# A change to a kernel

A Trainium2 kernel in raw Bass. Each change is traced through the code before it is run; then its result is given, and at the end why.

## The inputs

From the reference program:

~~~python
D_MODEL = 1024
BATCH = 1
SEQ = 256
DEPTH = 2
CHUNK = 64
N_HEADS = 8
N_KV_HEADS = 2
HEAD_DIM = 64
ATTN_WIDTH = N_HEADS * HEAD_DIM
ROPE_DIM = HEAD_DIM // 4
ROPE_THETA = 500000.0
N_IDX_HEADS = 4
IDX_DIM = 64
TOPK_MAX = 256
Q_BLOCK = 128
SGU_CHUNK = 128
SGU_GROUPS = 8
SGU_WIDTH = D_MODEL - ATTN_WIDTH
SGU_GROUP_DIM = SGU_WIDTH // SGU_GROUPS
D_FF = -(-(8 * D_MODEL) // (3 * 256)) * 256
PLE_DIM = 256
ALPHA = (2 * DEPTH) ** 0.25
BETA = (8 * DEPTH) ** -0.25
LN_EPS = 1e-5
Q_COLS = N_HEADS * HEAD_DIM
KV_COLS = N_KV_HEADS * HEAD_DIM
IQ_COLS = N_IDX_HEADS * IDX_DIM
IK_COLS = IDX_DIM
IW_COLS = N_IDX_HEADS
IN_SPLITS = (Q_COLS, KV_COLS, KV_COLS, IQ_COLS, IK_COLS, IW_COLS, SGU_WIDTH, SGU_WIDTH)
IN_COLS = Q_COLS + 2 * KV_COLS + IQ_COLS + IK_COLS + IW_COLS + 2 * SGU_WIDTH
ROPE_THETA_2 = 10000.0
NORM_EPS = 1e-6
NEG_INF = -1e30
D_FF_2 = 4 * D_MODEL
MAX_POS_OFFSET = 4096
MLA_HEADS = 8
MLA_Q_RANK = 384
MLA_KV_RANK = 256
MLA_NOPE = 64
MLA_ROPE = 32
def setup_inputs(seed=0):
    out = dict(first_inputs(seed))
    for name, value in second_inputs(seed + 1).items():
        if name != "x":
            out[name + "_2"] = value
    return out
def setup_inputs(seed=0):
    import zlib
    import numpy as np
    out = dict(_drawn_inputs(seed))
    spreads = {}
    factors = {'sgu_b': 8.0,
     'sgu_ln_g': 8.0,
     'sgu_ln_b': 8.0,
     'norm_mix_2': 3.071,
     'mla_q_lat_norm_2': 8.0,
     'mla_kv_lat_norm_2': 5.66,
     'mla_q_norm_2': 8.0,
     'mla_k_norm_2': 8.0,
     'dil_q_norm_2': 8.0,
     'dil_k_norm_2': 8.0,
     'diff_q_norm_2': 8.0,
     'diff_k_norm_2': 8.0,
     'diff_lambda_2': 8.0,
     'diff_subln_2': 5.016,
     'moba_q_norm_2': 8.0,
     'moba_k_norm_2': 8.0}
    for name, (base, spread) in spreads.items():
        noise = np.random.default_rng([zlib.crc32(name.encode()), seed]).standard_normal(out[name].shape)
        drawn = base * np.exp(spread * noise) if base else spread * noise
        out[name] = __import__('jax').numpy.asarray(drawn.astype(out[name].dtype))
    for name, factor in factors.items():
        out[name] = (out[name] * factor).astype(out[name].dtype)
    return out
~~~

## The kernel

This version passes the check below. Parts that the changes do not touch are left out, as marked.

~~~python
import math
from contextlib import ExitStack
import numpy as np
import concourse.bass as bass
from concourse import mybir
F32 = mybir.dt.float32
BF16 = mybir.dt.bfloat16
I32 = mybir.dt.int32
ALU = mybir.AluOpType
ACT = mybir.ActivationFunctionType
X_ = mybir.AxisListType.X
F32R = mybir.dt.float32r
S, D = 256, 1024
SLOT = 2048
NBUF = 9
# ... lines 16 to 18 left out
LAM = 0.8 - 0.6 * math.exp(-0.3)
# ... lines 20 to 28 left out
def plan():
    out = []
    def all_rows(name, i, k, *cuts):
        for cols in cuts:
            out.append((name, i, (0, k), cols if isinstance(cols, list) else [cols]))
# ... lines 34 to 37 left out
    for i in range(2):
        all_rows("w_in", i, 1024, (0, 364), (364, 728), (728, 1092), (1092, 1604), (1604, 2116))
        all_rows("w_o", i, 1024, *halves)
        all_rows("w_ple", i, 256, *halves)
        all_rows("w_ple_gate", i, 1024, *halves)
        for c in range(12):
            if c < 11:
                all_rows("w_ffn_in", i, 1024, [(c * 256, c * 256 + 256), (DFF + c * 256, DFF + c * 256 + 256)])
            if 1 <= c <= 8:
                ada(*ADA[i * 8 + c - 1])
            if c:
                out.append(("w_ffn_out", i, (c * 256 - 256, c * 256), [(0, 1024)]))
# ... lines 50 to 66 stand in the diff
                all_rows("mlp_w1_2", i, 1024, (c * 512, c * 512 + 512))
            if i == 0 and c < 8:
                ada(*ADA[16 + c])
# ... lines 70 to 85 left out
    def up(self, kind, *keys):
        return self._signal(kind, keys, 1)
# ... lines 88 to 96 left out
    def at(self, kind, key):
        if (kind, key) not in self.value:
            return self.sems.get(kind), 1
        return self.sems[kind], self.value[kind, key]
# ... lines 101 to 109 left out
    def up(self):
        self.n += 1
        return self.events.up(self.kind, self.n)
    def at(self):
        return self.events.at(self.kind, self.n)
class Waits:
    def __init__(self, eng):
        self.eng, self.past = eng, {}
    def wait_ge(self, sem, value):
        if self.past.get(id(sem), 0) < value:
            self.eng.wait_ge(sem, value)
            self.past[id(sem)] = value
def program(nc, W, xd, xTd, pTd, posd, pos2d, colvd, cstd, cstbd, vecd, sgwd, smalld, out):
    with ExitStack() as ctx:
        def sb(name, shape, dt=F32):
            return ctx.enter_context(nc.sbuf_tensor(name, shape, dt))
        def sem(name):
            return ctx.enter_context(nc.semaphore(name))
        with nc.sbuf_tensor("RAW", [128, NBUF, SLOT], F32) as RAW:
            pass
        WB = sb("WB", [128, NBUF, SLOT], F32R)
        X = sb("X", [128, 2, 1024])
        XTH = sb("XTH", [128, 8, 256], F32R)
        XTL = sb("XTL", [128, 8, 256], F32R)
        MIX = sb("MIX", [128, 2, 1024])
        H = sb("H", [128, 2, 3072])
        GB = sb("GB", [128, 2, 1024])
# ... lines 137 to 139 left out
        E = sb("E", [128, 2, 1024])
        PET = sb("PET", [128, 2, 768])
        SCR = sb("SCR", [128, 1024])
# ... lines 143 to 148 stand in the diff
        cst = sb("cst", [128, C_END])
        cstb = sb("cstb", [128, 7 * 128], BF16)
        selb = sb("selb", [128, 2, 256], BF16)
# ... lines 152 to 156 left out
        trig = SQ[:, 0:320].rearrange("p (n t f) -> p n t f", n=4, t=2)
# ... lines 158 to 161 left out
        with nc.sbuf_tensor("T", [128, 16, 256], F32) as T:
            pass
        HTH = sb("HTH", [128, 8, 256], F32R)
        HTL = sb("HTL", [128, 8, 256], F32R)
        banks = [ctx.enter_context(nc.psum_tensor(f"ps{i}", [128, 512], F32)) for i in range(8)]
# ... lines 167 to 171 left out
        GBT = GB[:, :, :].rearrange("p t n -> p (t n)").rearrange("p (k n) -> p k n", k=8)
# ... lines 173 to 175 left out
        KD = MIX[:, :, 0:384].rearrange("p t (a b d) -> p t a b d", a=3, b=2)
        MQ = H[:, :, 2304:3072]
        MK = GB[:, :, 0:768]
# ... lines 179 to 195 left out
        def do(part, *args):
            order.append((part, args))
        free = [(b, []) for b in range(8)]
# ... lines 199 to 282 left out
        def linear(name, lhs, after, evac, touter=False, mid=None, guard=None, pad=(0, 0)):
            its = chunk_items(name)
            w, kts = its[0]["w"], its[-1]["a"] + its[-1]["n"]
            g = uid()
            ps = [take(), None]
            def slot(it, t):
                b, fr = ps[t]
                do("mm", it, t, lhs, [(b, 0, w, (g, t) if it is its[-1] else None)], it is its[0], it is its[-1],
                   after[t] if it is its[0] else [], fr if it is its[0] else [], pad[t] if it is its[0] else 0)
                if t:
                    used(it)
            if touter:
                assert len(its) <= cur["pairs"]
                advance()
                for t in range(2):
                    if t:
                        while guard is not None and not guard():
                            yield
                        if mid:
                            mid()
                        ps[1] = take()
                    for it in its:
                        slot(it, t)
                        if t and it is its[0]:
                            advance(1)
                        if it is not its[-1]:
                            yield
                    evac(t, ps[t][0], ("mm", (g, t)))
                advance()
                flush()
                yield
                return
            ps[1] = take()
            for it in its:
                advance()
                for t in range(2):
                    slot(it, t)
                if it is not its[-1]:
                    yield
            for t in range(2):
                evac(t, ps[t][0], ("mm", (g, t)))
            flush()
            yield
        def linear2(name, lhs, after, evacs, mid, pad=(0, 0)):
# ... lines 327 to 329 left out
            ps = [[take(), None], [take(), None]]
            gs = uid(), uid()
# ... lines 332 to 362 left out
        def run(gen):
            for _ in gen:
                pass
        def partial(name, parts, ps, first, last, evac=None):
# ... lines 367 to 391 left out
            return ("mm", its[-1][0]["id"])
# ... lines 393 to 395 left out
        def turn(srcs, after, dst, rows=128, pad=0):
            outs = []
            for a in range(0, len(srcs), 4):
                part = srcs[a:a + 4]
                b, fr = take()
                g, eng = uid(), alt()
                do("turn", g, part, dst(a, len(part)), rows, b, eng, after, fr, 0 if a else pad)
# ... lines 403 to 405 left out
        def turn_halves(srcs, after, dh, dl, t, pad=0):
            outs = []
            for a in range(0, len(srcs), 4):
                part = srcs[a:a + 4]
                b, fr = take()
                g, n = uid(), len(part)
                do("halves", g, part, dh[:, a:a + n, tok(t)], dl[:, a:a + n, tok(t)], b, after, fr, 0 if a else pad)
                outs.append(("tl", g))
                give(b, outs[-1])
            return outs
        def to_XT(src, n, after, t, pad=0):
            return turn_halves([src[:, t, k * 128:k * 128 + 128] for k in range(n)], after, XTH, XTL, t, pad)
        def col(n):
            if cur["col"] + n > 256:
                cur["col"] = 0
            c = cur["col"]
            cur["col"] += n
# ... lines 423 to 428 stand in the diff
                yield
                if steps:
                    for f in steps.pop(0):
                        f()
                    yield
            for fs in steps:
# ... lines 435 to 440 stand in the diff
        e_free = [[], []]
        p_free = [[], []]
        def attention(units, scale, filler=None, steps=1, pads=(), first=0):
            n = len(units)
            def scores(u, pad):
                u["id"] = uid()
                u["pad"] = pad
                u["scale"] = scale
                u["ps"] = []
                offset = 0
                for segs in u["banks"]:
# ... lines 452 to 457 left out
                    u["ps"].append((b, fr, cols, segs))
                do("scores", u)
                nseg = sum(len(cols) for _, _, cols, _ in u["ps"])
                u["mx"] = col(nseg)
                if u["joint"]:
                    u["m1"] = col(1)
                    u["jsums"] = None
                u["nb"] = col(1 if u["joint"] else nseg)
                i = u["i"] = cur["buf"] % 2
                cur["buf"] += 1
                if u["joint"]:
                    u["jsums"] = col(nseg)
                u["e_free"] = e_free[i]
                do("soft", u)
# ... lines 472 to 481 stand in the diff
                              lambda a, c: PET[:, i, a * 128:(a + c) * 128].rearrange("p (n q) -> p n q", n=c), 128, pad)
                e_free[i] = [u["t"][-1]]
            def values(u):
# ... lines 485 to 487 left out
                ok["op"] = ("pv", u["id"])
# ... lines 489 to 492 left out
            for k in range(n + 2):
                if k < n:
                    if "bank" not in units[k]["ok"]:
                        units[k]["ok"]["bank"] = take()
                    scores(units[k], 0 if k else first)
                if 1 <= k <= n:
                    turns(units[k - 1], pads[k - 1] if k <= len(pads) else 2)
# ... lines 500 to 505 stand in the diff
            def done():
                g = uid()
                b = ok["bank"][0]
                do("normalise", g, b, dst, sums, col(nh), nh, dv, ok["op"])
# ... lines 510 to 515 left out
        xt_w = [[("xl0", t)] for t in range(2)]
# ... lines 517 to 523 left out
        gb_free = xt_w[0] + xt_w[1]
        sel_free, pt_free, mix_free, t_pe = [], [], [[], []], []
        def ln_tile(key, t, after, between=None):
# ... lines 527 to 555 left out
        def turn_T(srcs, after, base, t, rows=128, pad=0):
            return turn(srcs, after, lambda a, c: T[0:rows, base + a:base + a + c, tok(t)], rows, pad)
        for i in range(2):
# ... lines 559 to 585 left out
            fill = gelus()
# ... lines 587 to 621 left out
            SM = [col(8), col(8)]
            keys_, units = [], []
            for t in range(2):
# ... lines 625 to 629 left out
                for a in range(0, 4, per):
# ... lines 631 to 636 left out
                    units.append(dict(banks=[segs[0:per], segs[per:]], joint=False, diff=False, same=True,
                                      after=tw + [("sel", (i, t))], vafter=hw[0] + hw[1],
                                      sums=[SM[t][:, h:h + 1] for h in hh], outs=outs, ok=ok,
# ... lines 640 to 662 left out
            def out_start():
# ... lines 664 to 667 left out
                yield from linear("w_o", "x", mo, put_o(0), touter=True, guard=lambda: tail["go"], pad=(0, 3),
                                  mid=lambda: mo[1].extend(to_XT(MIX, 8, [keys_[1]["out"], sgo], 1, pad=3)))
            fill = chain(gating(), out_start())
# ... lines 671 to 673 left out
            t_pe = [keys_[1]["op"]]
            sel_free = [keys_[1]["op"]]
            run(linear("w_o", "x", mo, put_o(1), touter=True,
                       mid=lambda: x_n.__setitem__(0, ln_tile((i, 1, 0), 0, rw[0]))))
# ... lines 678 to 682 left out
            xt_w = xt_n
# ... lines 684 to 703 left out
            for c in range(12):
                if c < 11:
# ... lines 706 to 708 left out
                    gen = linear("w_ffn_in", "x", xt_w, put)
# ... lines 710 to 732 left out
            if i == 0:
                xt_w = [[], []]
                def mid_in():
                    xt_w[1][:] = to_XT(X, 8, x_w[1], 1)
            else:
                do("lambdas", col(2), list(scr["free"]))
                scr["free"] = [("lam_dot", 0)]
                xt_w, go = norm_mod(0, 0, gb_free)
# ... lines 741 to 755 left out
            t_pe = [partial("w_ffn_out", [part9, part_], acc4, False, True, last)]
            pt_free = list(t_pe)
# ... lines 758 to 760 left out
        def gain(layer, k, hf):
# ... lines 762 to 766 left out
            do("gain", g, layer, k, hf, b, mod_w[(layer, 3 * k + 2)], fr, list(vg_free[k]))
# ... lines 768 to 776 left out
        def put_H(name, c, a, b_, lst):
            def put(t, b, done):
                do("hin", (name, c, t), H[:, t, a:b_], b, b_ - a, done)
                lst[t].append(("hin", (name, c, t)))
                give(b, lst[t][-1])
            return put
        def qk_pair(key, x, nh, hd, hf, r0, cos, sin, w, after, sqt, box, out_):
            r = col(nh)
            def first():
                do("qk_sq", key, x, sqt[:, 0:nh * hd], nh, r, after + box["free"])
                do("rsqrt", ("qk", key), r, 1.0 / hd, 1e-6, ("qk_sum", key))
                box["free"] = [("qk_sum", key)]
            def second():
                do("qk_rope", key, x, nh, hd, hf, r0, cos, sin, w, r, list(scr["free"]))
                scr["free"] = [("qk", key)]
                out_.append(("qk", key))
                if w is None:
# ... lines 794 to 799 stand in the diff
            names = (("dil_q_norm_2", "dil_k_norm_2") if i == 0 else
                     ("diff_q_norm_2", "diff_k_norm_2", "moba_q_norm_2", "moba_k_norm_2"))
            do("tables", i, names, list(tb_free))
            table = {(n, t): [TB[:, n, t, j, :].rearrange("p (a f) -> p a f", a=2) for j in range(2)]
# ... lines 804 to 809 stand in the diff
                    def put(t, b, done):
                        do("lat", (c, t), MIX[:, t, a:b_], b, b_ - a, [done] + xt_w[t])
# ... lines 812 to 814 left out
                run(linear2("even_w_in_2", "x", xt_w, [put_lat(0, 0, 384), put_lat(1, 384, 672)], mid,
                            pad=(10, 0)))
                lnw = [[], []]
                for t in range(2):
                    for n_, (a, w_, nm) in enumerate(((0, 384, "mla_q_lat_norm_2"), (384, 256, "mla_kv_lat_norm_2"))):
                        ss = col(1)
                        do("lat_sq", (t, n_), MIX[:, t, a:a + w_], w_, ss, lw[t] + scr["free"])
                        scr["free"] = [("lat_sq", (t, n_))]
# ... lines 823 to 829 stand in the diff
                    run(linear("mla_w_uq_2", 0, ltw, put_H("mq", c, 2304 + c * 384, 2688 + c * 384, qw)))
                kw = [[], []]
# ... lines 832 to 835 left out
                run(linear("mla_w_ukv_2", 3, ltw, put))
                mvw = []
                def put(t, b, done):
                    do("hin", ("mv", 0, t), MV[:, t, :], b, 512, done, vec_free[2])
# ... lines 840 to 855 stand in the diff
                    for t in range(2):
                        mr[n, t] = []
# ... lines 858 to 864 stand in the diff
                tw = []
# ... lines 866 to 875 stand in the diff
                    nk = 128 * (t + 1)
                    ok = {}
                    ok.update(normalised(ok, MIX[:, t, 0:512].rearrange("p (h d) -> p h d", h=8), SMm[t], 8, 64))
                    keys_.append(ok)
                    per = 4 // (t + 1)
                    for a in range(0, 8, per):
                        hh = list(range(a, a + per))
                        segs = [(T[0:96, h, tok(t)], T[0:96, 8 + h, 0:nk], nk, (nk - 128, 128, maskb(B_TRI)))
                                for h in hh]
                        outs = [(h * 64, 64, [(n_ * (t + 1) + kb, MV[:, kb, h * 64:h * 64 + 64])
                                              for kb in range(t + 1)]) for n_, h in enumerate(hh)]
# ... lines 887 to 900 stand in the diff
            else:
                dw = [[[], []] for _ in range(6)]
                def part(cs_):
                    for c in cs_:
                        yield from linear("odd_w_in_2", "x", xt_w, put_H("odd", c, c * 512, c * 512 + 512, dw[c]))
                ch, cr = {}, {}
                for n, c in enumerate((0, 1, 3, 4)):
# ... lines 908 to 921 stand in the diff
                tw, twm = [], []
# ... lines 923 to 931 stand in the diff
                        b = ok["bank"][0]
                        r = col(4)
# ... lines 934 to 942 stand in the diff
                    ok = {"n": 4}
                    ok["done"] = diff_done(t, ok)
                    keys_.append(ok)
                    for a in (0, 2):
# ... lines 947 to 951 left out
                        outs = [(h * 128, 128, [(n_ * (t + 1) + kb, H[:, kb, 1024 + h * 128:1152 + h * 128])
                                                for kb in range(t + 1)]) for n_, h in enumerate((a, a + 1))]
# ... lines 954 to 960 stand in the diff
                units = []
                n_out, nm_out = 8, "odd_w_out_2"
# ... lines 963 to 968 stand in the diff
                yield from linear(nm_out, "x", xo_w, gated_put(i, 0, 0, xg), touter=True, guard=lambda: tail["go"], pad=(0, 3),
                                  mid=lambda: xo_w[1].extend(
                                      to_XT(MIX, n_out, [keys_[1]["out"], keys_[3]["out"]], 1, pad=2)))
            fill = out_start()
            for t in range(2):
# ... lines 974 to 976 left out
                ok.update(normalised(ok, MIX[:, t, d0:d0 + nh * 64].rearrange("p (h d) -> p h d", h=nh), SMd[t], nh, 64))
                keys_.append(ok)
                if i == 0:
                    for h in range(4):
# ... lines 981 to 990 left out
                        units.append(dict(banks=[segs[0:at_], segs[at_:]], joint=True, diff=False, same=False, after=tw2,
                                          ok=ok, vafter=dw[2][0] + dw[2][1], sums=[SMd[t][:, h:h + 1]], outs=outs,
# ... lines 993 to 1007 left out
            t_pe = [keys_[3]["op"]]
# ... lines 1009 to 1021 left out
            xt_w = mod
            mid = (lambda go=go: go(1, pad=2))
# ... lines 1024 to 1033 left out
            for c in range(9):
                if c == 0:
                    gen = linear2("mlp_w1_2", "x", xt_w, [put_f(0), put_f(1)], mid, pad=(11, 0))
                    next(gen)
                    continue
                if 2 <= c < 8:
                    gen = linear("mlp_w1_2", "x", xt_w, put_f(c))
# ... lines 1041 to 1076 left out
            t_pe = [partial("mlp_w2_2", [part_], acc4, False, True, last)]
            x_w = xg
            xt_w = mod
            gb_free = list(t_pe)
        events = Events(sem)
        up, landed, at = events.up, events.landed, events.at
# ... lines 1083 to 1086 left out
        def sync_program(eng):
            on = Waits(eng)
            def load(it, after):
# ... lines 1090 to 1092 left out
                eng.dma_start(RAW[:, it["raw"], 0:w], W[it["off"]:it["off"] + 128 * w].rearrange("(p w) -> p w", p=128)
                              ).then_inc(*landed(f"raw{it['raw']}", it["id"]))
# ... lines 1095 to 1106 left out
        def gpsimd_program(eng):
# ... lines 1108 to 1115 left out
            def rsqrt(key, x, scale, eps, summed):
                on.wait_ge(*at("cst", 0))
                on.wait_ge(*at(*summed))
                eng.tensor_scalar(x, x, scale, eps, ALU.mult, ALU.add).then_inc(*own.up())
# ... lines 1120 to 1130 left out
            def sgu_ln(i, gw, mean, ss, nb, _):
# ... lines 1132 to 1134 left out
                for t in range(2):
                    on.wait_ge(*at("ln_ss", (i, t)))
                    eng.tensor_scalar(ss[t], ss[t], 1.0 / 512, 1e-5, ALU.mult, ALU.add).then_inc(*own.up())
# ... lines 1138 to 1146 left out
                for t in range(2):
                    x = GB[:, t, 512:1024]
                    on.wait_ge(*at("sgu_g", (i, t)))
                    eng.tensor_tensor(x, x, VEC[:, 2560:3072], ALU.add).then_inc(*up("sgu_ln", (i, t)))
# ... lines 1151 to 1166 left out
        def tensor_program(eng):
# ... lines 1168 to 1173 left out
            def mm(it, t, lhs, outs, first, last, after, fr, pad):
# ... lines 1175 to 1179 left out
                on.wait_ge(*at("wl", it["id"]))
                w, n = it["w"], it["n"]
                hi, lo = (WB[:, p, 0:n * w].rearrange("p (k w) -> p k w", k=n) for p in (it["high"], it["raw"]))
                for o, (b, c0, cw, key) in enumerate(outs):
                    for j in range(n):
                        xh, xl = stationary(lhs, it["a"] + j, t)
                        ps = banks[b][:, 0:cw]
# ... lines 1187 to 1247 left out
            def scores(u):
# ... lines 1249 to 1261 left out
                for k, (b, _, cols, segs) in enumerate(u["ps"]):
# ... lines 1263 to 1273 left out
                    op.then_inc(*up("score", (u["id"], k)))
            def values(u, b, fr):
# ... lines 1276 to 1285 left out
                op.then_inc(*up("pv", u["id"]))
# ... lines 1287 to 1291 left out
        def scalar_program(eng):
# ... lines 1293 to 1350 left out
            def gelu(key, t, c, b, after):
                for e in after:
                    on.wait_ge(*at(*e))
                act(GB[:, t, c * 512:c * 512 + 512], banks[b][:, :], ACT.Gelu_apprx_tanh).then_inc(*up("gelu", key))
# ... lines 1355 to 1360 left out
            def sgu_ln(i, gw, mean, ss, nb, after):
                for e in after:
                    on.wait_ge(*at(*e))
                for t in range(2):
# ... lines 1365 to 1368 left out
                    act(SQ[:, 0:512], GB[:, t, 512:1024], ACT.Copy, accum_out=mean[t]).then_inc(*up("ln_sum", (i, t)))
# ... lines 1370 to 1381 left out
            def p_split(i, after):
# ... lines 1383 to 1386 left out
            def soft(u):
# ... lines 1388 to 1392 left out
                for q, (b, _, cols, _) in enumerate(u["ps"]):
# ... lines 1394 to 1399 left out
                    op.then_inc(*up("exp", (n, q)))
            def ple(key, t, c, b, after):
                for e in after:
                    on.wait_ge(*at(*e))
                act(GB[:, t, c * 512:c * 512 + 512], banks[b][:, :], ACT.Copy).then_inc(*up("ple", key))
            def gate(key, t, c, b, done, _):
                on.wait_ge(*at(*done))
                act(MIX[:, t, c * 512:c * 512 + 512], banks[b][:, :], ACT.Sigmoid).then_inc(*up("gate", key))
# ... lines 1408 to 1413 left out
            def relu2(key, t, c, b, done, after):
                fs = GB[:, t, (c % 2) * 512:(c % 2) * 512 + 512]
# ... lines 1416 to 1418 left out
                act(fs, banks[b][:, :], ACT.Relu).then_inc(*up("relu", key))
                on.wait_ge(*at("relu", key))
                act(fs, fs, ACT.Square).then_inc(*up("sq", key))
            def norm_sq(g, t, ss, after):
                for e in after:
                    on.wait_ge(*at(*e))
                act(MIX[:, t, :], X[:, t, :], ACT.Square, accum_out=ss).then_inc(*up("norm_sq", g))
# ... lines 1426 to 1447 left out
            def diff_out(t, b, r, op, after):
                on.wait_ge(*at(*op))
                act(MIX[:, t, 0:512], banks[b][:, :], ACT.Copy).then_inc(*up("diff_cp", t))
# ... lines 1451 to 1453 left out
                act(SCR[:, 0:512], MIX[:, t, 0:512], ACT.Square).then_inc(*up("diff_sq", t))
            parts = dict(split=split, x0=x0, setup=setup, turn=turn, halves=halves, ffn_turn=ffn_turn,
                         modulate=modulate, hin=hin, lat=lat, gelu=gelu, sel_score=sel_score, sgu_ln=sgu_ln,
                         p_split=p_split, soft=soft, ple=ple, gate=gate, ffn=ffn, relu2=relu2, norm_sq=norm_sq,
# ... lines 1458 to 1461 left out
        def vector_program(eng):
# ... lines 1463 to 1473 left out
            def setup():
# ... lines 1475 to 1493 left out
                eng.tensor_scalar(kk, ang, 1 / (2 * math.pi), MAGIC, ALU.mult, ALU.add).then_inc(*own.up())
                on.wait_ge(*own.at())
                eng.tensor_scalar(kk, kk, -MAGIC, None, ALU.add).then_inc(*own.up())
# ... lines 1497 to 1539 left out
            def ffn_turn(g, srcs, r2, b, _, __):
                on.wait_ge(*at("th", g))
                eng.tensor_tensor(HTL[:, r2:r2 + 2, :], banks[b][:, :].rearrange("p (n q) -> p n q", n=2),
                                  HTH[:, r2:r2 + 2, :].bitcast(F32), ALU.subtract).then_inc(*up("tl", g))
            def mod_scale(layer, k, scaled):
# ... lines 1545 to 1548 left out
                eng.scalar_tensor_tensor(out=scl, in0=scl, scalar=1.0,
                                         in1=colv[:, K_NRM + layer * 16 + k * 8:K_NRM + layer * 16 + k * 8 + 8],
                                         op0=ALU.add, op1=ALU.mult).then_inc(*up("scale", (layer, k)))
# ... lines 1552 to 1634 left out
            def p_split(i, _):
                on.wait_ge(*at("ph", i))
                eng.tensor_tensor(PTL[:, :, :], PR, PTH[:, :, :].bitcast(F32), ALU.subtract).then_inc(*up("pl", i))
            def soft(u):
                k = 0
                for q, (b, _, cols, _) in enumerate(u["ps"]):
                    nk = cols[0][1]
                    on.wait_ge(*at("score", (u["id"], q)))
                    eng.tensor_reduce(u["mx"][:, k:k + len(cols)],
                                      banks[b][:, 0:nk * len(cols)].rearrange("p (n k) -> p n k", k=nk), X_, ALU.max
# ... lines 1645 to 1647 left out
                if u["joint"]:
                    on.wait_ge(*own.at())
                    eng.tensor_reduce(u["m1"], mx, X_, ALU.max).then_inc(*own.up())
# ... lines 1651 to 1659 stand in the diff
                eng.reciprocal(r4, u["s4"]).then_inc(*own.up())
                on.wait_ge(*own.at())
                on.wait_ge(*at("lam", 0))
# ... lines 1663 to 1668 left out
                for n_ in range(2):
                    e0 = E[:, i, n_ * nk:n_ * nk + nk]
                    op = eng.scalar_tensor_tensor(out=e0, in0=e0, scalar=r4[:, n_:n_ + 1],
                                                  in1=E[:, i, (2 + n_) * nk:(3 + n_) * nk], op0=ALU.mult, op1=ALU.add)
# ... lines 1673 to 1678 stand in the diff
                                  r.unsqueeze(2).broadcast_to([128, nh, dv]), ALU.mult).then_inc(*up("norm", g))
            def sgw_mask(i):
                on.wait_ge(*at("sgw", i))
# ... lines 1682 to 1684 left out
            def gating(i, gh, b, _):
                on.wait_ge(*at("colv", 0))
                on.wait_ge(*at("gating", (i, gh)))
                for gg in range(4):
                    gr = gh * 4 + gg
                    op = eng.scalar_tensor_tensor(out=MIX[:, :, 512 + gr * 64:576 + gr * 64],
                                                  in0=banks[b][:, gg * 128:gg * 128 + 128].rearrange("p (t d) -> p t d", t=2),
                                                  scalar=colv[:, K_SGB + i * 8 + gr:K_SGB + i * 8 + gr + 1],
                                                  in1=GB[:, :, gr * 64:gr * 64 + 64], op0=ALU.add, op1=ALU.mult)
                op.then_inc(*up("gated", (i, gh)))
            def residual(key, t, c, b, after):
# ... lines 1696 to 1698 left out
                eng.scalar_tensor_tensor(out=xs, in0=xs, scalar=ALPHA, in1=banks[b][:, :], op0=ALU.mult, op1=ALU.add
# ... lines 1700 to 1708 left out
            def ln_apply(key, t, mv):
# ... lines 1710 to 1716 left out
                eng.scalar_tensor_tensor(out=xs, in0=xs, scalar=mv[:, 1:2], in1=VEC[:, 1024:2048], op0=ALU.mult,
                                         op1=ALU.add).then_inc(*up("ln", key))
            def norm_apply(g, t, ss):
                on.wait_ge(*at("rsqrt", ("nt", g)))
                eng.tensor_scalar(MIX[:, t, :], X[:, t, :], ss, None, ALU.mult).then_inc(*up("hn", g))
            def gate(key, t, c, b, _, after):
# ... lines 1723 to 1725 left out
                eng.tensor_tensor(ms, ms, GB[:, t, c * 512:c * 512 + 512], ALU.mult).then_inc(*own.up())
# ... lines 1727 to 1736 left out
            def add_out(key, t, c, b, after):
# ... lines 1738 to 1740 left out
                eng.tensor_tensor(xs, xs, banks[b][:, :], ALU.add).then_inc(*up("add_out", key))
            def lambdas(lt, after):
# ... lines 1743 to 1749 left out
                eng.tensor_reduce(lt, l2, X_, ALU.add).then_inc(*up("lam_dot", 0))
# ... lines 1751 to 1753 left out
                eng.tensor_scalar(lam[:, 1:2], lam[:, 0:1], LAM, -1.0, ALU.add, ALU.mult).then_inc(*up("lam", 0))
# ... lines 1755 to 1766 left out
            def qk_sq(key, x, sqt, nh, r, _):
                on.wait_ge(*at("qk_sq", key))
                eng.tensor_reduce(r, sqt.rearrange("p (h d) -> p h d", h=nh), X_, ALU.add).then_inc(*up("qk_sum", key))
            def qk_rope(key, x, nh, hd, hf, r0, cos, sin, w, r, free_):
# ... lines 1771 to 1779 left out
                else:
                    on.wait_ge(*at("tables", (0, 1, 1, 1) if key[0] == "dil" else (1, 3, 1, 1)))
# ... lines 1782 to 1786 left out
            def gated_put(key, t, c, k, b, after, x_after):
                ms, xs = MIX[:, t, c * 512:c * 512 + 512], X[:, t, c * 512:c * 512 + 512]
# ... lines 1789 to 1794 left out
                eng.tensor_tensor(xs, xs, ms, ALU.add).then_inc(*up("gx", key))
            def diff_out(t, b, r, _, __):
                on.wait_ge(*at("diff_sq", t))
                eng.tensor_reduce(r, SCR[:, 0:512].rearrange("p (h d) -> p h d", h=4), X_, ALU.add
                                  ).then_inc(*up("diff_sum", t))
            def diff_norm(t, r):
                x3 = MIX[:, t, 0:512].rearrange("p (h d) -> p h d", h=4)
                on.wait_ge(*at("rsqrt", ("diff", t)))
# ... lines 1803 to 1805 left out
                eng.tensor_tensor(x3, x3, subl.unsqueeze(1).broadcast_to([128, 4, 128]), ALU.mult
                                  ).then_inc(*up("diff_norm", t))
# ... lines 1808 to 1814 stand in the diff
                         gated_put=gated_put, diff_out=diff_out, diff_norm=diff_norm)
            for part, args in order:
                if part in parts:
                    parts[part](*args)
# ... lines 1819 to 1894 left out
~~~

## The check

Each version is built for the chip and then run in the instruction-level simulator with its race detector on. The run must end, and the outputs must be finite and agree with the reference within bounds. A version can fail by a data race, a semaphore race, a deadlock, NaN or inf, wrong values, a read of memory that it has not written, or a refusal by the build. The simulator fills memory that was never written with NaN and refuses most reads of bytes that still belong to an earlier tile.

## Change 1, to the kernel above

~~~diff
--- before.py
+++ after.py
@@ -50,17 +50,17 @@
     for i in range(2):
         if i == 0:
             all_rows("even_w_in_2", 0, 1024, (0, 384), (384, 672))
+            all_rows("even_w_in_2", 0, 1024, (2208, 2592))
             all_rows("mla_w_uq_2", 0, 384, (0, 384), (384, 768))
             all_rows("mla_w_ukv_2", 0, 256, [(h * 128, h * 128 + 64) for h in range(8)],
                      [(h * 128 + 64, h * 128 + 128) for h in range(8)])
             q1, q2, k1, k2 = ([(x0 + c * 64, x0 + c * 64 + 64) for c in PAIRED[n:n + 6]] for x0 in (672, 1440)
                               for n in (0, 6))
-            all_rows("even_w_in_2", 0, 1024, (2208, 2592), (2592, 2976), q1, q2, k1, k2)
+            all_rows("even_w_in_2", 0, 1024, q1, q2, k1, k2, (2592, 2976))
             all_rows("even_w_out_2", 0, 768, *halves)
         else:
-            all_rows("odd_w_in_2", 0, 1024, (0, 512), (512, 1024), (1024, 1536))
-            all_rows("odd_w_in_2", 0, 1024, (1536, 2048), (2048, 2560))
-            all_rows("odd_w_in_2", 0, 1024, (2560, 3072))
+            all_rows("odd_w_in_2", 0, 1024, (0, 512), (512, 1024), (1536, 2048), (2048, 2560))
+            all_rows("odd_w_in_2", 0, 1024, (1024, 1536), (2560, 3072))
             all_rows("odd_w_out_2", 0, 1024, *halves)
         for c in range(9):
             if c < 8:
@@ -143,6 +143,8 @@
         SQ = sb("SQ", [128, 512])
         ACC = sb("ACC", [128, 2, 512])
         with nc.sbuf_tensor("TB", [128, 4, 2, 2, 64], F32) as TB:
+            pass
+        with nc.sbuf_tensor("SQ2", [128, 512], F32) as SQ2:
             pass
         PTH = sb("PTH", [128, 2, 256], F32R)
         PTL = sb("PTL", [128, 2, 256], F32R)
@@ -423,6 +425,7 @@
             return st[:, c:c + n]
         scr = {"free": [("cstb", 0)]}
         sq = {"free": [("trig", 0)]}
+        sq2 = {"free": []}
         def weave(gen, steps):
             steps = list(steps)
             for _ in gen:
@@ -435,6 +438,15 @@
                 for f in fs:
                     f()
                 yield
+        def lined(gen, steps):
+            for fs in steps:
+                if fs is None:
+                    next(gen, None)
+                else:
+                    for f in fs:
+                        f()
+                yield
+            run(gen)
         def chain(*gens):
             for ge in gens:
                 yield from ge
@@ -472,10 +484,13 @@
                 for k, (b, *_) in enumerate(u["ps"]):
                     give(b, ("exp", (u["id"], k)))
                 u["x"] = ("exp", (u["id"], len(u["ps"]) - 1))
+            def ends(u):
                 if u["diff"]:
                     u["r4"], u["c2"] = col(4), col(2)
                     do("differ", u)
                     u["x"] = ("differ", u["id"])
+                if u["joint"]:
+                    do("joint", u)
             def turns(u, pad):
                 i = u["i"]
                 u["t"] = turn([E[:, i, c:c + 128] for c in u["blocks"]], [u["x"]] + p_free[i],
@@ -500,6 +515,10 @@
                 if filler is not None:
                     for _ in range(steps if isinstance(steps, int) else steps[k]):
                         next(filler, None)
+                if k < n and units[k]["diff"]:
+                    ends(units[k])
+                if 1 <= k <= n and units[k - 1]["joint"]:
+                    ends(units[k - 1])
                 if k >= 2:
                     values(units[k - 2])
         def normalised(ok, dst, sums, nh, dv):
@@ -794,6 +813,7 @@
                     tb_free.append(("qk", key))
             return first, second
         tb_free = list(pt_free)
+        sq2["free"] = list(pt_free)
         for i in range(2):
             mid = (lambda go=go: go(1, pad=2))
             gb_x = xt_w
@@ -804,6 +824,7 @@
                      for n in range(len(names)) for t in range(2)}
             tb_free = []
             e_box = [None, None]
+            normed = []
             if i == 0:
                 lw = [[], []]
                 def put_lat(c, a, b_):
@@ -823,7 +844,12 @@
                         do("rsqrt", ("lat", t, n_), ss, 1.0 / w_, 1e-6, ("lat_sq", (t, n_)))
                         do("lat_norm", (t, n_), MIX[:, t, a:a + w_], ss, sm[nm])
                         lnw[t].append(("lat_norm", (t, n_)))
-                ltw = [turn_halves([MIX[:, t, k * 128:k * 128 + 128] for k in range(5)], lnw[t] + t_pe, HTH, HTL, t, pad=2 if t else 9)
+                dw = [[[], []] for _ in range(3)]
+                def dils(*cs_):
+                    for c in cs_:
+                        yield from linear("even_w_in_2", "x", xt_w, put_H("dil", c, c * 384, c * 384 + 384, dw[c // 2]))
+                run(dils(4))
+                ltw = [turn_halves([MIX[:, t, k * 128:k * 128 + 128] for k in range(5)], lnw[t] + t_pe, HTH, HTL, t, pad=1 if t else 2)
                        for t in range(2)]
                 qw = [[], []]
                 for c in range(2):
@@ -840,16 +866,13 @@
                     mvw.append(("hin", ("mv", 0, t)))
                     give(b, mvw[-1])
                 run(linear("mla_w_ukv_2", 3, ltw, put))
-                dw = [[[], []] for _ in range(3)]
-                def dils(*cs_):
-                    for c in cs_:
-                        yield from linear("even_w_in_2", "x", xt_w, put_H("dil", c, c * 384, c * 384 + 384, dw[c // 2]))
                 qkr = [[], []]
                 ch = {}
                 for c in range(4):
                     for t in range(2):
                         ch[c, t] = qk_pair(("dil", c, t), H[:, t, c * 384:c * 384 + 384], 6, 64, 32, 0,
-                                           *table[c // 2, t], None, dw[c // 2][t], SQ, sq, qkr[t])
+                                           *table[c // 2, t], None, dw[c // 2][t], (SQ, SQ2)[t], (sq, sq2)[t],
+                                           qkr[t])
                 mch, mr = {}, {}
                 e_box = [{"free": list(e_free[0])}, {"free": list(e_free[1])}]
                 for n, (x_, ww, nm) in enumerate(((MQ, qw, "mla_q_norm_2"), (MK, kw, "mla_k_norm_2"))):
@@ -858,7 +881,7 @@
                         mch[n, t] = qk_pair(("mla", n, t), x_[:, t, :], 8, 96, 16, 64, COS[:, t, 8:40:2],
                                             SIN[:, t, 8:40:2], sm[nm], ww[t], E[:, n, :], e_box[n], mr[n, t])
                 gs = [lambda k=k, hf=hf: gain(0, k, hf) for k in range(2) for hf in range(2)]
-                run(weave(dils(4, 5, 0), [[mch[0, 0][0], mch[1, 0][0]], [gs[0], mch[0, 0][1], mch[0, 1][0]],
+                run(weave(dils(0, 1), [[mch[0, 0][0], mch[1, 0][0]], [gs[0], mch[0, 0][1], mch[0, 1][0]],
                                           [gs[1], mch[1, 0][1], mch[1, 1][0]], [gs[2], mch[0, 1][1]],
                                           [gs[3], mch[1, 1][1]]]))
                 e_free[0], e_free[1] = e_box[0]["free"], e_box[1]["free"]
@@ -866,10 +889,13 @@
                 for t in range(2):
                     for n, (x_, base) in enumerate(((MQ, 0), (MK, 8))):
                         tw += turn_T([x_[:, t, h * 96:h * 96 + 96] for h in range(8)], mr[n, t] + t_pe, base, t, 96)
-                fill = weave(dils(1, 2, 3), [[ch[0, 0][0]], [ch[0, 1][0], ch[0, 0][1]], [ch[0, 1][1], ch[1, 0][0]],
-                                             [ch[1, 1][0], ch[1, 0][1]], [ch[1, 1][1], ch[2, 0][0]],
-                                             [ch[2, 1][0], ch[2, 0][1]], [ch[2, 1][1], ch[3, 0][0]],
-                                             [ch[3, 1][0], ch[3, 0][1]], [ch[3, 1][1]]])
+                fill = lined(dils(2, 3, 5), [
+                    None, [ch[0, 0][0], ch[0, 1][0]], None,
+                    [ch[0, 0][1], ch[1, 0][0]], None,
+                    [ch[0, 1][1], ch[1, 1][0]], None,
+                    [ch[1, 0][1], ch[2, 0][0]], [ch[1, 1][1], ch[2, 1][0]],
+                    [ch[2, 0][1], ch[3, 0][0]], [ch[2, 1][1], ch[3, 1][0]],
+                    [ch[3, 0][1]], None, [ch[3, 1][1]]])
                 SMm = [col(8), col(8)]
                 keys_, units = [], []
                 for t in range(2):
@@ -887,14 +913,14 @@
                         units.append(dict(banks=[segs], joint=False, diff=False, same=True, after=tw, vafter=mvw, ok=ok,
                                           sums=[SMm[t][:, h:h + 1] for h in hh], outs=outs,
                                           blocks=[c * 128 for c in range(per * (t + 1))]))
-                attention(units, 96 ** -0.5, fill, (3, 2, 2, 2, 2, 2, 1, 1))
+                attention(units, 96 ** -0.5, fill, (3, 2, 2, 2, 2, 2, 1, 0))
                 run(fill)
                 t_pe = [keys_[1]["op"]]
                 tw2 = []
                 for t in range(2):
                     for x0, base in ((0, 0), (768, 6)):
                         tw2 += turn_T([H[:, t, x0 + n * 128:x0 + n * 128 + 128] for n in range(6)], qkr[t] + t_pe,
-                                      base, t, pad=0 if t or base else 13)
+                                      base, t, pad=0 if t or base else 2)
                 SMd = [col(4), col(4)]
                 units = []
                 n_out, nm_out = 6, "even_w_out_2"
@@ -908,14 +934,14 @@
                     for t in range(2):
                         cr[c, t] = []
                         ch[c, t] = qk_pair(("odd", c, t), H[:, t, c * 512:c * 512 + 512], 8, 64, 32, 0, *table[n, t],
-                                           None, dw[c][t], SQ, sq, cr[c, t])
+                                           None, dw[c][t], (SQ, SQ2)[t], (sq, sq2)[t], cr[c, t])
                 def turn_qk(c, t, base, lst):
                     lst.extend(turn_T([H[:, t, c * 512 + h * 128:c * 512 + h * 128 + 128] for h in range(4)],
                                       cr[c, t] + t_pe, base, t))
                 e_box = [{"free": list(e_free[0])}, {"free": list(e_free[1])}]
                 gs = [lambda k=k, hf=hf: gain(1, k, hf) for k in range(2) for hf in range(2)]
                 run(weave(chain(linear2("odd_w_in_2", "x", xt_w, [put_H("odd", c, c * 512, c * 512 + 512, dw[c])
-                                                                  for c in range(2)], mid, pad=(11, 0)), part((2, 3))),
+                                                                  for c in range(2)], mid, pad=(11, 0)), part((3, 4))),
                           [[ch[0, 0][0]], [gs[0], ch[0, 1][0], ch[0, 0][1]], [gs[1], ch[0, 1][1], ch[1, 0][0]],
                            [gs[2], ch[1, 1][0], ch[1, 0][1]], [gs[3], ch[1, 1][1]]]))
                 e_free[0], e_free[1] = e_box[0]["free"], e_box[1]["free"]
@@ -923,9 +949,13 @@
                 for c in range(2):
                     for t in range(2):
                         turn_qk(c, t, 4 * c, tw)
-                fill = weave(part((4, 5)), [[ch[3, 0][0]], [ch[3, 1][0], ch[3, 0][1]], [ch[3, 1][1], ch[4, 0][0]],
-                                            [ch[4, 1][0], ch[4, 0][1]], [ch[4, 1][1]]]
-                             + [[lambda c=c, t=t: turn_qk(c, t, 4 * c - 4, twm)] for c in (3, 4) for t in range(2)])
+                fill = lined(part((2, 5)), [
+                    None, [ch[3, 0][0], ch[3, 1][0]], None,
+                    [ch[3, 0][1], ch[4, 0][0]],
+                    None, [ch[3, 1][1], ch[4, 1][0]],
+                    None, [ch[4, 0][1]],
+                    [ch[4, 1][1]], [lambda: turn_qk(3, 0, 8, twm), lambda: turn_qk(3, 1, 8, twm)],
+                    [lambda: turn_qk(4, 0, 12, twm), lambda: turn_qk(4, 1, 12, twm)]])
                 units, keys_ = [], []
                 def diff_done(t, ok):
                     def done():
@@ -934,9 +964,9 @@
                         do("diff_out", t, b, r, ok["op"], list(scr["free"]))
                         give(b, ("diff_cp", t))
                         do("rsqrt", ("diff", t), r, 1.0 / 128, 1e-6, ("diff_sum", t))
-                        do("diff_norm", t, r)
                         scr["free"] = [("diff_sum", t)]
                         ok["out"] = ("diff_norm", t)
+                        normed.append(lambda: do("diff_norm", t, r))
                     return done
                 for t in range(2):
                     nk = 128 * (t + 1)
@@ -954,7 +984,7 @@
                         units.append(dict(banks=bks, joint=False, diff=True, same=True, after=tw, vafter=dw[2][0] + dw[2][1],
                                           s4=s4, nk=nk, sums=[s4[:, j:j + 1] for j in range(4)], outs=outs, ok=ok,
                                           blocks=[c * 128 for c in range(2 * (t + 1))]))
-                attention(units, 0.125, fill, (2, 3, 3, 3, 1, 1), pads=(2, 2, 12, 6))
+                attention(units, 0.125, fill, (3, 1, 2, 2, 2, 1), pads=(2, 2, 3, 3))
                 run(fill)
                 tw2 = twm
                 SMd = [col(8), col(8)]
@@ -963,6 +993,8 @@
             xg, xo_w, tail = [[], []], [[], []], {"go": False}
             def out_start():
                 while "out" not in keys_[2]:
+                    if normed:
+                        normed.pop(0)()
                     yield
                 xo_w[0][:] = to_XT(MIX, n_out, [keys_[0]["out"], keys_[2]["out"]], 0)
                 yield
@@ -1651,9 +1683,9 @@
                     mx = u["m1"]
                 on.wait_ge(*own.at())
                 eng.tensor_scalar(u["nb"], mx, -u["scale"], None, ALU.mult).then_inc(*up("nb", u["id"]))
-                if u["joint"]:
-                    on.wait_ge(*at("exp", (u["id"], len(u["ps"]) - 1)))
-                    eng.tensor_reduce(u["sums"][0], u["jsums"], X_, ALU.add).then_inc(*own.up())
+            def joint(u):
+                on.wait_ge(*at("exp", (u["id"], len(u["ps"]) - 1)))
+                eng.tensor_reduce(u["sums"][0], u["jsums"], X_, ALU.add).then_inc(*own.up())
             def differ(u):
                 i, nk, r4, c2 = u["i"], u["nk"], u["r4"], u["c2"]
                 on.wait_ge(*at("exp", (u["id"], 1)))
@@ -1673,6 +1705,7 @@
                 op.then_inc(*up("differ", u["id"]))
             def normalise(g, b, dst, sums, r, nh, dv, done):
                 on.wait_ge(*at(*done))
+                on.wait_ge(*own.at())
                 eng.reciprocal(r, sums).then_inc(*own.up())
                 on.wait_ge(*own.at())
                 eng.tensor_tensor(dst, banks[b][:, 0:nh * dv].rearrange("p (h d) -> p h d", h=nh),
@@ -1808,7 +1841,7 @@
             parts = dict(split=split, x0=x0, setup=setup, ada=ada, sum=total, turn=turn, halves=halves,
                          ffn_turn=ffn_turn, mod_scale=mod_scale, modulate=modulate, rope_in=rope_in,
                          sel_start=sel_start, sel_score=sel_score, sel_round=sel_round, sel_mask=sel_mask,
-                         p_split=p_split, soft=soft, differ=differ, normalise=normalise, sgw_mask=sgw_mask,
+                         p_split=p_split, soft=soft, joint=joint, differ=differ, normalise=normalise, sgw_mask=sgw_mask,
                          gating=gating, residual=residual, ln_stats=ln_stats, ln_apply=ln_apply,
                          norm_apply=norm_apply, gate=gate, ffn=ffn, add_out=add_out, lambdas=lambdas,
                          lat_norm=lat_norm, mla_k=mla_k, qk_sq=qk_sq, qk_rope=qk_rope,
~~~

### Trace

1. The diff, hunk by hunk.
 - `plan()`: even chunk order becomes (0,384), (384,672), (2208,2592), mla, q1, q2, k1, k2, (2592,2976). The odd order becomes 0, 1, 3, 4, 2, 5 in 512-column chunks.
 - SBUF: a new `SQ2`, [128, 512] F32, opened and closed after `TB` closes and before `PTH` opens.
 - `sq2 = {"free": []}`, and later `sq2["free"] = list(pt_free)`.
 - `lined`: a new interleaver.
 - `ends` holds `differ` and a new Vector part `joint`. It runs after the filler and before `values`.
 - Even layer: `dils(4)` runs early, then `dils(0, 1)`, and the filler is `dils(2, 3, 5)`. Squares for t=1 go to `SQ2`. Pads and step counts change.
 - Odd layer: `part((3, 4))` runs first, with filler `part((2, 5))`. Squares for t=1 go to `SQ2`. `diff_norm` is deferred through `normed`.
 - Vector: `joint` is split from `soft`, and `normalise` gains `on.wait_ge(*own.at())`.

2. Weight order. Does the consumption match the plan? Even: `dils(4)`, then the two mla matrices, then `dils(0, 1)`, then `dils(2, 3, 5)`. The plan has 2208 (c=4), mla, q1, q2, k1, k2 (c=0..3), 2592 (c=5). These agree. Odd: linear2 takes 0 and 1, `part((3, 4))` takes 1536 and 2048, `part((2, 5))` takes 1024 and 2560. These agree too.

3. `lined`. `None` advances the generator once, with a default, so exhaustion is harmless. `run(gen)` drains the rest. `attention` is followed by `run(fill)`, so every step is emitted. No part is lost.

4. `joint`. In `soft` the reduction of `jsums` came after the max and `nb` of the same unit. It now follows at k = index+1, before `values` of that unit at k = index+2. It still waits on `("exp", (id, last))`. It increments `own`, and `normalise` now waits for `own.at()` before `eng.reciprocal(r, sums)`. `own.at()` names the latest own increment in Vector order, which is at or after the last `joint`, and everything it names was issued earlier on Vector. The Vector queue is FIFO, so the wait can be met. The sum is covered, and no cycle appears here.

5. `differ` runs for k < n after the filler of the same k, and `turns(units[k-1])` runs at the next k. `u["x"]` is therefore already `("differ", id)` when turns reads it. Closed by `if k < n and units[k]["diff"]: ends(units[k])`.

6. `normed`. `diff_norm` is emitted by `normed.pop(0)()` inside `while "out" not in keys_[2]`. Two entries exist, and `to_XT` waits for `keys_[1]["out"]`, which is a key. At least two passes of that loop are needed before `keys_[2]["out"]` appears; the step counts of that attention are left out. Not settled, and not needed below.

7. Where does `SQ2` lie? The code's idiom is `with nc.sbuf_tensor("RAW", ...) as RAW: pass` followed by `WB = sb(...)` of the same shape, and weights are loaded through RAW, while the matmuls read their halves `hi` and `lo` through WB. Leaving the `with` frees the bytes for the next allocation. `TB` is 4·2·2·64 = 1024 floats, 4096 B per partition. It is freed, and `PTH` (2048 B) and `PTL` (2048 B) take its bytes. `SQ2`, 512 floats or 2048 B, is opened after `TB` is freed, so it starts at the same address, is freed again, and `PTH` starts there as well. Hence `SQ2` equals bytes 0..2047 of `TB`.

8. Which tables are those? `TB[:, n, t, j, :]` has offset n·256 + t·128 + j·64 floats. n=0 covers 0..255 and n=1 covers 256..511. `SQ2` covers exactly n = 0 and 1. In the even layer `names` has two entries, so all live tables lie under `SQ2`. In the odd layer the two diff tables do.

9. Are the tables dead by the time `SQ2` is written? Even filler by hand:
 - second entry: `ch[0,0][0], ch[0,1][0]`. The squares of (0,0) go to SQ, those of (0,1) to SQ2. x is 6·64 = 384 floats, so `sqt[:, 0:384]` overwrites all of n=0 and n=1 t=0.
 - fourth entry: `ch[0,0][1], ch[1,0][0]`. `qk_rope` for (0,0) takes `*table[0, 0]`, TB floats 0..127, which now hold squares.
 - sixth entry: `ch[0,1][1], ch[1,1][0]`. Rope (0,1) takes `*table[0, 1]`, floats 128..255, and then the squares of (1,1) are written into floats 0..383.
 The tables are live.

10. Does anything order these accesses? `qk_sq` is given `after + box["free"]`. For (1,1) these are `dw[0][1]` and `("qk_sum", ("dil", 0, 1))`. In Vector order, sum (0,1) stands before rope (0,0), sum (1,0) and rope (0,1). The ScalarE square of (1,1) therefore needs nothing from rope (0,1). The two are emitted next to each other, with no `soft` between them to bring in a later Vector increment. `tb_free` collects `("qk", key)`, but only the next layer's `tables` waits on it, not `qk_sq`. The read of `table[0, 1]` and the write of SQ2 are unordered on every schedule.

11. Table write against first square: `sq2["free"]` is `list(pt_free)`, which guards only PTH and PTL. No wait on `("tables", ...)` stands in that list. The lines of `tables` and `qk_sq` are left out, so an indirect order is possible there. Step 10 does not depend on it.

12. Odd layer: the units are built with `vafter=dw[2][0] + dw[2][1]` before the filler is advanced. Chunk 2 is now in `part((2, 5))`, a lazy generator, so both lists are empty and the concatenation copies nothing. `values` reads H[:, kb, 1024:...] with no direct wait on the evacuation of chunk 2. Later exp waits may cover part of it. This is a second possible race, met later.

13. Weighing. Swapped order, `joint` and `normalise` hold up. `SQ2` over live `TB` is certain: the rope uses squares as cosines and sines, finite but wrong, and the ScalarE write crosses the Vector read without a wait. The detector meets that unordered pair in the first filler, before any output comparison. The forecast is a data race, with wrong values behind it.

Verdict before the run: it fails with a data race (chance of passing: 3 in 100).

### Result

The version read memory that it had not written, or went out of bounds.

~~~text
RuntimeError: Attempt to read data for sbuf tensor TB (id: 20) accessed memory that's potentially conflicting with
  - SQ2 (line 147, 
~~~

## Trying a fix

Steps 7 to 10 found it: the refused read of `TB` (id 20) hits bytes last written as `SQ2`, line 147; the rest is cut. `SQ2` needs bytes idle during both fillers, with a guard. Step 12's empty `vafter` needs a live list.

~~~diff
--- before.py
+++ after.py
@@ -145,6 +145,5 @@
         with nc.sbuf_tensor("TB", [128, 4, 2, 2, 64], F32) as TB:
             pass
-        with nc.sbuf_tensor("SQ2", [128, 512], F32) as SQ2:
-            pass
+        SQ2 = MIX[:, 1, 512:1024]
         PTH = sb("PTH", [128, 2, 256], F32R)
         PTL = sb("PTL", [128, 2, 256], F32R)
@@ -890,4 +889,5 @@
                     for n, (x_, base) in enumerate(((MQ, 0), (MK, 8))):
                         tw += turn_T([x_[:, t, h * 96:h * 96 + 96] for h in range(8)], mr[n, t] + t_pe, base, t, 96)
+                sq2["free"] = list(mr[1, 1])
                 fill = lined(dils(2, 3, 5), [
                     None, [ch[0, 0][0], ch[0, 1][0]], None,
@@ -927,4 +927,5 @@
             else:
                 dw = [[[], []] for _ in range(6)]
+                dw[2][1] = dw[2][0]
                 def part(cs_):
                     for c in cs_:
@@ -982,5 +983,5 @@
                         outs = [(h * 128, 128, [(n_ * (t + 1) + kb, H[:, kb, 1024 + h * 128:1152 + h * 128])
                                                 for kb in range(t + 1)]) for n_, h in enumerate((a, a + 1))]
-                        units.append(dict(banks=bks, joint=False, diff=True, same=True, after=tw, vafter=dw[2][0] + dw[2][1],
+                        units.append(dict(banks=bks, joint=False, diff=True, same=True, after=tw, vafter=dw[2][0],
                                           s4=s4, nk=nk, sums=[s4[:, j:j + 1] for j in range(4)], outs=outs, ok=ok,
                                           blocks=[c * 128 for c in range(2 * (t + 1))]))
~~~

`TB` keeps its bytes and no space is added. The upper half of `MIX` for t=1 holds latents until the last MLA rope, now awaited, and attention output only after the filler. In the odd layer the evacuated projection follows its last read. The shared list brings both evacuations of chunk 2 to `values`. Left-out readers of `MIX` and the deferred `diff_norm` remain the risks, smaller than the fault closed. Chance of passing: 72 in 100.

The patched version passed the check.

The run confirms that the refusal is gone with `SQ2` on `MIX[:, 1, 512:1024]`; the patched version was not run on a chip. The squares leave the live tables, so this is a cure, and two buffers remain. The first even square into `SQ2` now waits for the last MLA rope. That those `MIX` bytes are idle was judged partly from left-out lines. The `vafter` hunk was not tested alone, so that fault is not proven.

## Why change 1 failed

The rule is the check's own: it refuses most reads of bytes that belong to another tile. Before the change nothing was opened over `TB` that the filler wrote: the squares of both token tiles went to `SQ`, handed on through `sq["free"]`.

A chip would be harmed too (not run): the code would rotate with squares in place of cosines and sines.

The trace in hindsight. Steps 7 to 9 reached the cause. The ranking in step 13 went wrong, and so did its verdict of a data race. Nothing in the run refutes the missing wait that step 10 describes, but step 10 passed over an earlier pair. Step 13 says the detector "meets that unordered pair in the first filler, before any output comparison", but compared the race only with the output check, not with the ownership check.

The earlier pair was in step 9 already: square (0,1), then rope (0,0). It is ordered. `qk_sq` on Vector waits `on.wait_ge(*at("qk_sq", key))` and reduces (0,1) in the second filler entry, ahead of the rope in the fourth. An ordered read of bytes last written under another name is no race, yet the check refuses most such reads, this one among them. Step 10 moved on to square (1,1), two entries later.

Step 12's missing direct wait, `vafter=dw[2][0] + dw[2][1]` with chunk 2 still in the lazy filler, was mended in the same try. The failing run did not report it, so it is no shown fault. The printed lines do not establish whether another wait already covered it.

To carry over. When a new SBUF tensor is opened over a closed one, list which slices of the old name are still read afterwards. If such a read follows the new write in order, and the old name has not written those bytes again in between, expect this simulator, which refuses most such reads, to refuse it as another tile's bytes, ahead of a later unordered pair.
